# A change to a kernel

A Trainium2 kernel in Tile. Each change is traced through the code before it is run; then its result is given, and at the end why.

## The inputs

From the reference program:

~~~python
D_MODEL = 1024
BATCH = 1
SEQ = 1024
DEPTH = 2
RNN_WIDTH = 1024
RNN_BLOCKS = 16
RNN_CONV = 4
LRU_C = 8.0
NSA_HEADS = 16
NSA_KV_HEADS = 4
HEAD_DIM = 64
GQA_REP = NSA_HEADS // NSA_KV_HEADS
CMP_BLOCK = 32
CMP_STRIDE = 16
CMP_HIDDEN = 128
SLC_BLOCK = 64
SLC_TOPK = 4
WINDOW = 256
Q_CHUNK = 64
FORCE_BONUS = 1.0e4
ROPE_THETA = 500000.0
ROPE_DIM = HEAD_DIM // 4
SC_WIDTH = D_MODEL
SC_CONV = 3
D_FF = 2816
FFN_CONV = 3
EPS = 1e-6
NEG = -1e30
AB_SPLITS = (RNN_WIDTH, RNN_WIDTH, NSA_HEADS * HEAD_DIM) + (NSA_KV_HEADS * HEAD_DIM,) * 6 + (3 * NSA_HEADS,)
AB_IN = sum(AB_SPLITS)
AB_MIX = RNN_WIDTH + NSA_HEADS * HEAD_DIM
kernel_name = 'hybrid_rglru_nsa_shortconv_trunk'
~~~

The reference program's inputs, by name, type and shape:

~~~text
x: float32 [1, 1024, 1024]
c: float32 [1, 1024]
mod_w: float32 [2, 1024, 6144]
mod_b: float32 [2, 6144]
norm_mix_pre: float32 [2, 1024]
norm_mix_post: float32 [2, 1024]
norm_ffn_pre: float32 [2, 1024]
norm_ffn_post: float32 [2, 1024]
ab_w_in: float32 [1, 1024, 4656]
ab_conv_w: float32 [1, 4, 1024]
ab_conv_b: float32 [1, 1024]
lru_w_r: float32 [1, 16, 64, 64]
lru_b_r: float32 [1, 1024]
lru_w_i: float32 [1, 16, 64, 64]
lru_b_i: float32 [1, 1024]
lru_lam: float32 [1, 1024]
cmp_pe_k: float32 [1, 32, 64]
cmp_pe_v: float32 [1, 32, 64]
cmp_wk1: float32 [1, 2048, 128]
cmp_wk2: float32 [1, 128, 64]
cmp_wv1: float32 [1, 2048, 128]
cmp_wv2: float32 [1, 128, 64]
ab_w_out: float32 [1, 2048, 1024]
sc_w_in: float32 [1, 1024, 3072]
sc_conv_w: float32 [1, 3, 1024]
sc_conv_b: float32 [1, 1024]
sc_w_out: float32 [1, 1024, 1024]
ffn_w_gate: float32 [2, 1024, 2816]
ffn_w_up: float32 [2, 1024, 2816]
ffn_conv_w: float32 [2, 3, 2816]
ffn_conv_b: float32 [2, 2816]
ffn_w_down: float32 [2, 2816, 1024]
~~~

## The kernel

This version passes the check below. Parts that the changes do not touch are left out, as marked.

~~~python
import math
from contextlib import ExitStack
import itertools
import numpy as np
import concourse.bass as bass
import concourse.tile as tile
from concourse import mybir
from concourse._compat import with_exitstack
import concourse._compat as _compat
def _warn_once_fixed(msg, *args, **kwargs):
    kwargs.pop("level", None)
    pass
_compat.warn_once_per_call_stack = _warn_once_fixed
_compat.log.warn_once_per_call_stack = _warn_once_fixed
try:
    import concourse.bass as _b
    _b.log.warn_once_per_call_stack = _warn_once_fixed
except Exception:
    pass
FT = mybir.dt.float32
FR = mybir.dt.float32r
BF = mybir.dt.bfloat16
AF = mybir.ActivationFunctionType
OP = mybir.AluOpType
AX = mybir.AxisListType
PSUM = bass.MemoryType.PSUM
DRAM = bass.MemoryType.DRAM
T = 1024
D = 1024
NT = 8
NH = 16
NG = 4
HD = 64
FF = 2816
NF = FF // 128
NCMP = 64
NBLK = 16
NEG = -1e30
LRU_C = 8.0
EPS = 1e-6
def _col_layout():
    lay, off = {}, 0
    for name, n in (("c", 8), ("mod_b0", 48), ("mod_b1", 48),
                    ("mix_pre0", 8), ("mix_pre1", 8), ("mix_post0", 8), ("mix_post1", 8),
                    ("ffn_pre0", 8), ("ffn_pre1", 8), ("ffn_post0", 8), ("ffn_post1", 8),
                    ("ab_cw", 32), ("ab_cb", 8), ("b_r", 8), ("b_i", 8), ("lam", 8),
                    ("pe_k", 16), ("pe_v", 16), ("sc_cw", 24), ("sc_cb", 8),
                    ("ffn_cw0", 66), ("ffn_cw1", 66), ("ffn_cb0", 22), ("ffn_cb1", 22),
                    ("ident", 128), ("wk2", 128), ("wv2", 64),
                    ("tkc", 96), ("rst", 96), ("cmask", 512), ("win", 384)):
        lay[name] = (off, n)
        off += n
    return lay, off
COL, NCOL = _col_layout()
N_SMALL, N_MID = COL["wk2"][0], COL["win"][0]
def _unit_order():
    order = []
    def mod(i, *vs):
        return [("mod", i, v, k) for v in vs for k in range(8)]
    for k in range(8):
        order += [("modk", k, h) for h in range(2)]
        order += [("ab", j) for j, after in zip((24, 25, 36), (0, 1, 2)) if after == k]
    later = mod(0, 2, 4, 3)
    ab = [("ab", 28), ("ab", 29), ("k1", 0), ("k1", 1)]
    ab += [("ab", j) for j in (26, 27, 32)] + [("v1", 0), ("v1", 1)]
    ab += [("ab", j) for j in (33, 16, 17, 18, 19, 20, 21, 22, 23, 34, 35)]
    ab += [("ab", 0), ("ab", 8)]
    for j in range(7):
        ab += [("ab", j + 1), ("lru", j), ("ab", 9 + j)]
    ab += [("lru", 7), ("ab", 30), ("ab", 31)]
    for n, u in enumerate(ab):
        order.append(u)
        if u[0] == "ab" and later and n > 0:
            order.append(later.pop(0))
    order.extend(later)
    for g in range(4):
        order += [("abo", 2 * g), ("abo", 2 * g + 1), ("abo", 8 + 2 * g), ("abo", 9 + 2 * g)]
    def ffn(i, mods):
        for c in range(NF // 2 + 1):
            if c < NF // 2:
                for f in (2 * c, 2 * c + 1):
                    order.extend([("fg", i, f), ("fu", i, f)])
                    if mods and f > 1:
                        order.append(mods.pop(0))
            if c == NF // 2:
                order.extend(mods)
                order.extend(("fd", i, f) for f in range(NF - 4, NF))
            elif 0 < c < NF // 2 - 1:
                order.extend([("fd", i, 2 * c - 2), ("fd", i, 2 * c - 1)])
                if mods:
                    order.append(mods.pop(0))
    ffn(0, mod(0, 5) + mod(1, 1, 0))
    mods = mod(1, 2, 4, 3)
    for c in range(5):
        if c < 4:
            for j in (2 * c, 2 * c + 1):
                for k in (1, 2, 0):
                    order.append(("sc", 8 * k + j))
                    if mods:
                        order.append(mods.pop(0))
        if c in (1, 2):
            order.extend([("sco", 2 * c - 2), ("sco", 2 * c - 1)])
        if c == 4:
            order.extend(("sco", j) for j in range(4, 8))
    ffn(1, mod(1, 5))
    return order
UNITS = _unit_order()
GATES = ("ab", 36)
N_FIRST = 19
def _is_raw(u):
    return u[0] in ("mod", "modk", "lru")
def _is_mod(u):
    return u[0] == "mod"
class K:
    def __init__(self, ctx, tc, aps, stop_after=None, dbg=None):
        self.ctx, self.tc, self.nc = ctx, tc, tc.nc
        self.aps = aps
        self.stop_after = stop_after
        self.dbg = dbg or {}
    def pool(self, name, bufs=1, **kw):
        return self.tc.tile_pool(name=name, bufs=bufs, reuse_waits="tile", **kw)
    def col(self, name, j=0, n=1):
        o = COL[name][0] + j
        return self.colt[:, o:o + n]
    def pool_sub(self, out, a, b):
        self.nc.gpsimd.tensor_tensor(out, a, b, op=OP.subtract)
    def pool_add(self, out, a, b):
        self.nc.gpsimd.tensor_tensor(out, a, b, op=OP.add)
    def w_init(self, ns, nw):
        self.ns, self.nw = ns, nw
        self.w_next = 0
        self.w_st, self.w_hl = {}, {}
        self.w_dma_n, self.w_cap = 0, len(UNITS)
        self.w_done = set()
        self.w_split_n = 0
        self.w_used = set()
        self.mod_due = []
    def w_first(self, i):
        return i < N_FIRST and i % (self.n0 + self.ns) < self.n0
    def w_room(self):
        i = self.w_dma_n
        same = [k for k in range(i) if self.w_first(k) == self.w_first(i)]
        n = self.n0 if self.w_first(i) else self.ns
        return len(same) < n or same[-n] in self.w_done
    def w_pump(self, ahead):
        upto = min(len(UNITS), self.w_next + ahead)
        while True:
            moved = False
            while self.w_dma_n < min(len(UNITS), self.w_cap) and self.w_room():
                i = self.w_dma_n
                if self.w_first(i):
                    st = self.p_w0.tile([128, 1024], FT, name="w_st0", bufs=self.n0)
                else:
                    st = self.p_w.tile([128, 1024], FT, name="w_st", bufs=self.ns)
                n = 256 if UNITS[i][0] == "lru" else 1024
                self.nc.sync.dma_start(st[:, :n], self.aps["wu"][i][:, :n])
                self.w_st[i] = st
                self.w_dma_n += 1
                moved = True
            while self.w_split_n < upto and self.w_split_n < self.w_dma_n:
                i = self.w_split_n
                if _is_raw(UNITS[i]):
                    self.w_split_n += 1
                    moved = True
                    continue
                prev = [k for k in range(i) if not _is_raw(UNITS[k])]
                if len(prev) >= self.nw and prev[-self.nw] not in self.w_used:
                    break
                hi = self.p_w.tile([128, 1024], FR, name="w_hi", bufs=self.nw)
                lo = self.p_w.tile([128, 1024], FR, name="w_lo", bufs=self.nw)
                st = self.w_st.pop(i)
                if UNITS[i] == GATES:
                    h3, s3 = (x.rearrange("p (k n) -> p k n", n=128) for x in (hi, st))
                    self.nc.scalar.copy(h3[:, :, :64], s3[:, :, :64])
                    self.pool_sub(h3[:, :, 64:], s3[:, :, :64], h3[:, :, :64].bitcast(FT))
                    self.w_hl[i] = h3
                    self.w_done.add(i)
                    self.w_split_n += 1
                    moved = True
                    continue
                self.nc.scalar.copy(hi, st)
                for c in (slice(0, 512), slice(512, 1024)):
                    self.pool_sub(lo[:, c], st[:, c], hi[:, c].bitcast(FT))
                self.w_hl[i] = (hi.rearrange("p (k n) -> p k n", n=128), lo.rearrange("p (k n) -> p k n", n=128))
                self.w_done.add(i)
                self.w_split_n += 1
                moved = True
            if not moved:
                return
    def w_get(self, want, ahead=3):
        i = self.w_next
        assert UNITS[i] == want, (UNITS[i], want)
        self.w_pump(1)
        self.w_next += 1
        self.w_pump(ahead)
        if _is_raw(UNITS[i]):
            return i, self.w_st[i]
        assert i in self.w_hl, (i, want)
        return i, self.w_hl[i]
    def w_free(self, i, pump=0):
        if _is_raw(UNITS[i]):
            self.w_done.add(i)
            self.w_st.pop(i)
        else:
            self.w_hl.pop(i)
        self.w_used.add(i)
        if pump:
            self.w_pump(pump)
    def mod_unit(self, i, v, k):
        nc = self.nc
        ui, st = self.w_get(("mod", i, v, k))
        if k == 0:
            self.macc = self.new_macc(v)
            nc.vector.tensor_scalar(self.macc, st, self.cact[:, 0:1], None, op0=OP.mult)
        else:
            nc.vector.scalar_tensor_tensor(self.macc, st, self.cact[:, k:k + 1], self.macc, op0=OP.mult, op1=OP.add)
        self.w_free(ui)
        if k == 7:
            macc = self.macc
            def columns():
                m = self.psbig().rearrange("p a (b n) -> p (a b) n", n=128)
                for j in range(8):
                    nc.tensor.transpose(m[:, j, :], macc[:, j * 128:(j + 1) * 128], self.ident)
                mc = self.modc[:, i, v * 8:v * 8 + 8]
                nc.vector.tensor_reduce(mc, m, axis=AX.X, op=OP.add)
                nc.vector.tensor_tensor(mc, mc, self.col(f"mod_b{i}", v * 8, 8), op=OP.add)
            self.mod_due.append(columns)
    def mods_here(self, limit=99):
        n = 0
        while n < limit and self.w_next < len(UNITS) and _is_mod(UNITS[self.w_next]):
            self.mod_unit(*UNITS[self.w_next][1:])
            n += 1
            if n % 8 == 5 and self.mod_due:
                self.mod_due.pop()()
        if self.mod_due:
            self.mod_due.pop()()
    def mod_col(self, gain, i, v):
        c = self.p_sm.tile([128, 8], FT, name="rowc", bufs=2)
        self.nc.vector.scalar_tensor_tensor(c, self.modc[:, i, v * 8:v * 8 + 8], 1.0, self.col(gain, 0, 8), op0=OP.add, op1=OP.mult)
        return c
    def row(self, out, gain, i, v):
        nc = self.nc
        c = self.mod_col(gain, i, v)
        for h in range(2):
            ps = self.ps1()
            for k in range(4):
                nc.tensor.transpose(ps[:, k * 128:(k + 1) * 128], c[:, 4 * h + k:4 * h + k + 1].to_broadcast([128, 128]), self.ident)
            nc.scalar.copy(out[:, h * 512:(h + 1) * 512], ps)
    def rstd(self, x, junk):
        nc = self.nc
        v = self.p_sm.tile([128, 1], FT, name="rs_v", bufs=8)
        nc.scalar.activation(junk, x, AF.Square, accum_out=v)
        nc.vector.tensor_scalar(v, v, 1.0 / D, EPS, op0=OP.mult, op1=OP.add)
        r = self.p_sm.tile([128, 1], FT, name="rs_r", bufs=8)
        nc.gpsimd.tensor_tensor(r, v, self.mhalf, op=OP.pow)
        return r
    def bnd1(self, tt, rowG, src, dst, x, last=False):
        nc = self.nc
        s = slice(tt * 128, (tt + 1) * 128)
        nc.sync.dma_start(x, src[s, :])
        y = self.y[:, tt, :]
        r = self.rstd(y, self.junk())
        nc.vector.tensor_tensor(y, y, rowG, op=OP.mult)
        nc.vector.scalar_tensor_tensor(x, y, r, x, op0=OP.mult, op1=OP.add)
        nc.sync.dma_start(dst[s, :], x)
        if not last:
            r = self.rstd(x, self.junk())
            nc.scalar.activation(y, x, AF.Copy, scale=r)
        return r
    def hold(self, ws, r):
        t = self.p_sm.tile([128, 1], FT, name="hold", bufs=2)
        for hi, lo in ws:
            self.nc.gpsimd.tensor_tensor(t, hi[:, 0, 0:1].bitcast(FT), r, op=OP.mult)
    def to_h(self, src, half, A, B, tmp, ks=range(8)):
        nc = self.nc
        s = slice(half * 512, (half + 1) * 512)
        for k in ks:
            ps = self.ps1()
            for q in range(4):
                nc.tensor.transpose(ps[:, q * 128:(q + 1) * 128], src(4 * half + q)[:, k * 128:(k + 1) * 128], self.ident)
            hf = tmp()
            nc.vector.tensor_scalar(hf, ps, A[:, k:k + 1], B[:, k:k + 1], op0=OP.mult, op1=OP.add)
# ... lines 283 to 287 left out
    def proj(self, w, ps, m=128, halves=(0, 1)):
        hi, lo = w
        n = 0
        for k in range(8):
            for st, mv in ((hi, self.hh), (hi, self.hl), (lo, self.hh)):
                for h in halves:
                    self.nc.tensor.matmul(ps[:m, h, :], st[:, k, :m], mv[:, k, h * 512:(h + 1) * 512],
                                          start=(n == 0), stop=(n == 23))
                n += 1
    def down(self, tt, ws, acts, ps):
        n, last = 0, 3 * len(ws) - 1
        s = slice(tt * 128, (tt + 1) * 128)
        for (ah, al), (hi, lo) in zip(acts, ws):
            for st, mv in ((ah, hi), (ah, lo), (al, hi)):
                for h in range(2):
                    self.nc.tensor.matmul(ps[:, h, :], st[:, s], mv[:, 4 * h:4 * h + 4, :],
                                          start=(n == 0), stop=(n == last))
                n += 1
    def y_add(self, tt, ps):
        nc = self.nc
        y = self.y[:, tt, :]
        p = ps.rearrange("p a b -> p (a b)")
        if tt in self.y_has:
            nc.vector.tensor_tensor(y, p, y, op=OP.add)
        else:
            nc.scalar.copy(y, p)
            self.y_has.add(tt)
    def split(self, hi, lo, x, eng="pool", act=True):
        if act:
            self.nc.scalar.copy(hi, x)
        else:
            self.nc.vector.tensor_copy(hi, x)
        if eng == "pool":
            self.pool_sub(lo, x, hi.bitcast(FT))
        else:
            self.nc.vector.tensor_tensor(lo, x, hi.bitcast(FT), op=OP.subtract)
    def run(self):
        nc, tc, ctx, aps = self.nc, self.tc, self.ctx, self.aps
        self.p_c = ctx.enter_context(tc.tile_pool(name="const", bufs=1))
        self.p_sm = ctx.enter_context(tc.tile_pool(name="small", bufs=2))
        self.p_w = ctx.enter_context(tc.tile_pool(name="w", bufs=4))
        self.p_d = ctx.enter_context(tc.tile_pool(name="dram", bufs=1, space=DRAM))
        self.colt = self.p_c.tile([128, N_SMALL], FT, name="colt")
# ... lines 331 to 333 left out
        self.win = self.p_c.tile([128, 384], FT, name="win")
        o = COL["win"][0]
        nc.sync.dma_start(self.win, aps["cols"][:, o:o + 384])
        self.mhalf = self.p_c.tile([128, 1], FT, name="mhalf")
        nc.vector.memset(self.mhalf, -0.5)
        self.modc = self.p_c.tile([128, 2, 48], FT, name="modc")
        self.cact = self.p_c.tile([128, 8], FT, name="cact")
        nc.scalar.activation(self.cact, self.col("c", 0, 8), AF.Silu)
        self.w_init(3, 5)
        self.d_x = [self.p_d.tile([T, D], FT, name=f"d_x{i}") for i in range(3)]
        self.d_q = self.p_d.tile([NH, 2, HD, T], FT, name="d_q")
        self.d_k = self.p_d.tile([2, NG, 2, HD, T], FT, name="d_k")
        self.d_v = self.p_d.tile([2, NG, 128, NT * 2 * HD], FT, name="d_v")
        self.d_pg = self.p_d.tile([NG, NT, 128, 4, NCMP], FT, name="d_pg")
        self.d_rn = self.p_d.tile([8, 128, 2, T], FT, name="d_rn")
# ... lines 349 to 352 left out
        self.y = p_y.tile([128, NT, D], FT, name="y")
# ... lines 354 to 361 left out
    def mixer_ab_in(self, es, es_kv):
# ... lines 363 to 366 left out
        self.vcmp = p_ac.tile([128, NG, 2, HD], FR, name="vcmp")
        self.gates = p_ac.tile([128, NT, 48], FT, name="gates")
        self.sel = p_ac.tile([128, NG, NT, NBLK], FT, name="sel")
        self.psbig = lambda: p_ps.tile([128, 2, 512], FT, name="mm")
        self.ps1 = lambda: p_ps.tile([128, 2, 512], FT, name="mm")[:, 0, :]
        self.hh = p_h.tile([128, 8, T], FR, name="hh")
        self.hl = p_h.tile([128, 8, T], FR, name="hl")
        flat = lambda ps: ps.rearrange("p a b -> p (a b)")
        two = ("t1", "t2")
        mkbig = lambda p, two: lambda name, dt=FT: p.tile([128, 1024], dt, name=name, bufs=2 if name in two else 1)
        with self.pool("wkA0") as p:
            xs = []
            xt = p.tile([128, 8, T], FT, name="xt")
            self.new_macc = lambda v: self.p_sm.tile([128, D], FT, name="macc", bufs=1)
            self.p_w0, self.n0 = p, 4
            caps = (0,0,1,2,2,2,2,2)
            for tt in range(NT):
                xs.append(p.tile([128, D], FT, name="xs", bufs=5))
                nc.sync.dma_start(xs[tt], aps["x"][tt * 128:(tt + 1) * 128, :])
                self.w_cap = caps[tt]
                self.w_pump(0)
# ... lines 388 to 391 left out
            A = p.tile([128, 8], FT, name="A0")
# ... lines 393 to 395 left out
            def x_tile(tt):
                x = xs[tt]
                r = self.rstd(x, self.hl[:, tt, :])
                if tt < 5:
                    nc.gpsimd.tensor_scalar(x, x, r, 0.0, op0=OP.mult, op1=OP.add)
                else:
                    nc.vector.tensor_scalar(x, x, r, None, op0=OP.mult)
                psf = xps[tt % 3].rearrange("p a (b n) -> p (a b) n", n=128)
                for k in range(8):
                    nc.tensor.transpose(psf[:, k, :], x[:, k * 128:(k + 1) * 128], self.ident)
                nc.scalar.copy(xt[:, :, tt * 128:(tt + 1) * 128], psf)
            def mod_k(k, h, ui, w):
                st = w.rearrange("p (k n) -> p k n", n=256)
                if h == 0:
                    mas[k] = p.tile([128, 2, 2, 128], FT, name="ma", bufs=4)
# ... lines 411 to 430 left out
            def h_k(k):
                sc, sh = A[:, k:k + 1], self.modc[:, 0, k:k + 1]
                hf = p.tile([128, D], FT, name="xs", bufs=5)
                nc.scalar.activation(self.hh[:, k, :], xt[:, k, :], AF.Identity, scale=sc, bias=sh)
                nc.scalar.activation(hf, xt[:, k, :], AF.Identity, scale=sc, bias=sh)
                for s in (slice(0, 512), slice(512, 1024)):
                    self.pool_sub(self.hl[:, k, s], hf[:, s], self.hh[:, k, s].bitcast(FT))
                ks.append(k)
                for want in opened:
                    part(want, k)
            def part(want, k):
                w, ps = opened[want][1:]
                if want == GATES:
                    parts = ((w, self.hh, 128), (w, self.hl, 64))[::1 if k < 7 else -1]
                else:
                    parts = ((w[0], self.hh, 128), (w[1], self.hh, 128), (w[0], self.hl, 128))
                for n, (st, mv, m) in enumerate(parts):
                    for h in range(2):
                        nc.tensor.matmul(ps[:m, h, :], st[:, k, :m], mv[:, k, h * 512:(h + 1) * 512],
                                         start=(k == 0 and n == 0), stop=(k == 7 and n == len(parts) - 1))
            def next_unit():
                u = UNITS[self.w_next]
                ui, w = self.w_get(u, 1)
                if u[0] == "modk":
                    mod_k(u[1], u[2], ui, w)
                else:
                    opened[u] = (ui, w, self.psbig())
                    for k in ks:
                        part(u, k)
# ... lines 460 to 469 left out
        sp8 = p_ac.tile([128, 2, 8], FT, name="sp8")
        spt = p_ac.tile([128, 6, 8], FT, name="spt")
# ... lines 472 to 490 left out
        colt2 = p.tile([128, N_MID - N_SMALL], FT, name="colt2")
        nc.sync.dma_start(colt2, aps["cols"][:, N_SMALL:N_MID])
        def col2(name):
            o, n = COL[name]
            return colt2[:, o - N_SMALL:o - N_SMALL + n]
        due = []
        seq = itertools.count()
        def later(n, f):
            due.append((self.tick + n, next(seq), f))
        def run_due():
            now = sorted(d for d in due if d[0] <= self.tick)
            for d in now:
                due.remove(d)
            for d in now:
                d[2]()
        self.tick = 0
        def unit(want, m=128):
            ui, w = self.w_get(want)
            ps = self.psbig()
            self.proj(w, ps, m)
            self.w_free(ui)
            return ps
        def step():
            self.tick += 1
            run_due()
            self.mods_here()
        KCW = T + 16
        es_r = ExitStack()
        kcp = es_r.enter_context(self.pool("kc"))
        bdk = [p.tile([128, NG, 128], FR, name=f"bdk{b}") for b in range(2)]
        vcmp = self.vcmp
        z = p.tile([128, 128], FT, name="z")
# ... lines 523 to 526 left out
        for nm in ("wk2", "wv2"):
            n = COL[nm][1]
            hi, lo = p.tile([128, n], FR, name=nm + "h"), p.tile([128, n], FR, name=nm + "l")
# ... lines 530 to 532 left out
        def kc_unit(b, t):
            if t == 0:
                kcs[b] = []
                for e in range(2):
                    x = kcp.tile([128, NG, KCW], FR, name=f"kc{e}")
# ... lines 538 to 545 left out
            for s in range(2):
                for o in range(2):
                    src = flat(ps)[64 * s:64 * s + 64, o:]
                    r = slice(64 * o, 64 * o + 64)
                    g = 2 * t + s
                    nc.scalar.copy(hi[r, g, :T - o], src)
                    nc.vector.tensor_tensor(lo[r, g, :T - o], src, hi[r, g, :T - o].bitcast(FT), op=OP.subtract)
            step()
        def compress(b):
            kc = kcs[b]
            us = [self.w_get(("k1" if b == 0 else "v1", i)) for i in range(2)]
            ps = self.psbig()
            hid = ps[:, 0, 0:256]
            ba = p.tile([128, 128], FT, name="cba")
            nc.vector.memset(ba, 0.0)
            n = 0
            for lp in range(16):
                hi, lo = us[lp // 8][1]
                mv = [x[:, :, 2 * lp:2 * lp + 1009:16] for x in kc]
                for st, m in ((hi, mv[0]), (hi, mv[1]), (lo, mv[0])):
# ... lines 566 to 568 left out
            for lp in range(16):
                for st in us[lp // 8][1]:
                    nc.vector.scalar_tensor_tensor(ba, st[:, lp % 8, :].bitcast(FT), pe[:, lp:lp + 1], ba, op0=OP.mult, op1=OP.add)
            nc.tensor.transpose(ps[:, 1, 0:128], ba, self.ident)
            for u in us:
                self.w_free(u[0])
            bs = p.tile([128, 1], FT, name="cbias")
# ... lines 576 to 578 left out
            gh, gl_ = p.tile([128, 256], FR, name="cgh"), p.tile([128, 256], FR, name="cgl")
# ... lines 580 to 603 left out
        def k_unit(b, t):
            ps = unit(("ab", (28 if b == 0 else 32) + t))
            hi, lo = big("t1", FR), big("t2", FR)
            nc.scalar.copy(hi, flat(ps))
            nc.vector.tensor_tensor(lo, flat(ps), hi.bitcast(FT), op=OP.subtract)
            for e, x in enumerate((hi, lo)):
                for s in range(2):
                    nc.sync.dma_start(self.d_k[b, 2 * t + s, e], x[64 * s:64 * s + 64].bitcast(FT))
            step()
# ... lines 613 to 621 left out
        def gates_t():
            ps = self.psbig()
            for tt in range(NT):
                nc.tensor.transpose(ps[:, 0, tt * 64:(tt + 1) * 64], gl[:64, tt * 128:(tt + 1) * 128], self.ident[:64, :64])
            nc.scalar.copy(gates, ps[:, 0, :].rearrange("p (t c) -> p t c", c=64)[:, :, :48])
# ... lines 627 to 641 left out
        cs = rp.tile([128, 2, T], FT, name="cs")
        nc.sync.dma_start(cs, aps["rope"])
        def rope(rows, n):
            xs = []
            for x in range(2):
                a = rp.tile([128, T], FT, name=f"ra{x}")
                b = rp.tile([128, T], FT, name="ru")
                nc.sync.dma_start(a[:n], rows(x, 0))
                nc.sync.dma_start(b[:n], rows(x, 1))
                self.pool_add(a[:n], a[:n], b[:n])
                xs.append(a)
            c, s = cs[:n, 0], cs[:n, 1]
            for x in range(2):
                t = rp.tile([128, T], FT, name="rt")
                u = rp.tile([128, T], FT, name="ru")
                nc.vector.tensor_tensor(t[:n], xs[x][:n], c, op=OP.mult)
                nc.vector.tensor_tensor(u[:n], xs[1 - x][:n], s, op=OP.mult)
                nc.vector.tensor_tensor(t[:n], t[:n], u[:n], op=OP.subtract if x == 0 else OP.add)
                hi = rp.tile([128, T], FR, name="rh")
                lo = rp.tile([128, T], FR, name="rl")
# ... lines 662 to 668 left out
        def q_cmp(j, qh, ql):
# ... lines 670 to 678 left out
            def trans():
# ... lines 680 to 688 left out
                mx = p.tile([128, 16], FT, name="cmx")
# ... lines 690 to 693 left out
                sr = p.tile([128, 16], FT, name="csr")
# ... lines 695 to 698 left out
                if j % 2 == 0:
                    imps[g] = p.tile([128, NT, NCMP + 4], FT, name="imp")
# ... lines 701 to 706 left out
                nc.gpsimd.tensor_tensor(pg.rearrange("p (t s n) -> p t s n", t=NT, s=2), s4,
                                        g4[:, :, :, None].to_broadcast([128, NT, 2, NCMP]), op=OP.mult)
                dst = self.d_pg[g, :, :, 2 * (j % 2):2 * (j % 2) + 2, :].rearrange("t p s n -> p t (s n)")
                nc.sync.dma_start(dst, pg.rearrange("p (t n) -> p t n", t=NT))
                if j % 2 == 1:
                    topk(g)
            later(1, trans)
        def topk(g):
            im = imps[g]
            n = NT - 2
            s = p.tile([128, 5, n, NBLK], FT, name="tk")
            m8 = p.tile([128, n, 8], FT, name="tkm")
            c = p.tile([128, 2, n], FT, name="tkn")
# ... lines 720 to 747 left out
        def flush():
            while due:
                self.tick += 1
                run_due()
        later(2, lambda: rope(lambda x, e: self.d_q[:, e, 8 * x:8 * x + 8, :], 128))
        def v_unit(b, t, vt, mk_vx):
            ps = unit(("ab", (30 if b == 0 else 34) + t))
            nc.scalar.copy(vt, flat(ps))
            def v_t():
                ps = self.psbig()
                psf = ps.rearrange("p a (b n) -> p (a b) n", n=128)
                for tt in range(NT):
                    nc.tensor.transpose(psf[:, tt, :], vt[:, tt * 128:(tt + 1) * 128], self.ident)
                src = psf.rearrange("p t (g d) -> p g t d", g=2)
                for gg in range(2):
                    vx = mk_vx().rearrange("p (t e d) -> p t e d", t=NT, e=2)
                    nc.scalar.copy(vx[:, :, 0, :], src[:, gg])
                    nc.vector.tensor_tensor(vx[:, :, 1, :], src[:, gg], vx[:, :, 0, :].bitcast(FT), op=OP.subtract)
                    nc.sync.dma_start(self.d_v[b, 2 * t + gg], vx.rearrange("p t e d -> p (t e d)").bitcast(FT))
            later(2-b, v_t)
# ... lines 768 to 777 left out
        def conv(j):
            ps = unit(("ab", j))
            X = flat(ps)
            xc = big("t1")
            cw = lambda k: self.col("ab_cw", k * 8 + j)
            nc.scalar.activation(xc, X, AF.Identity, scale=cw(3), bias=self.col("ab_cb", j))
            for s in (1, 2, 3):
                nc.vector.scalar_tensor_tensor(xc[:, s:], X[:, :T - s], cw(3 - s), xc[:, s:], op0=OP.mult, op1=OP.add)
            xh, xl = big("t2", FR), big("t3", FR)
            self.split(xh, xl, xc)
            step()
            return xc, xh, xl
        def gate(j):
            ps = unit(("ab", 8 + j))
            gg = big("t4")
            nc.scalar.activation(gg, flat(ps), AF.Gelu_apprx_tanh)
            step()
            return gg
        def rnn(j, xc, xh, xl, gg):
            ui, bd = self.w_get(("lru", j))
            bh, bl = p.tile([128, 256], FR, name="bdh", bufs=1), p.tile([128, 256], FR, name="bdl", bufs=1)
# ... lines 799 to 826 left out
            nc.sync.dma_start(self.d_rn[j, :, 1, :], yl.bitcast(FT))
        nxt = conv(0), gate(0)
        for j in range(7):
            (x, gg), x1 = nxt, conv(j + 1)
            rnn(j, *x, gg)
            nxt = x1, gate(j + 1)
        rnn(7, *nxt[0], nxt[1])
        vxs = iter(("t4","t1","t1","t5"))
        v_unit(0, 0, big("t2"), lambda: big(next(vxs), FR))
# ... lines 836 to 839 left out
    def att_first(self):
        p = self.p_kv
        self.KV = {}
        self.load_k(0)
        self.order = [(g, qt) for g in range(NG) for qt in ((0, 4, 1, 5, 2, 6, 3, 7) if g < NG - 1 else (0, 4, 5, 1, 6, 2, 7, 3))]
        self.first = self.unit_load(*self.order[0])
    def load_k(self, g):
        ks = []
        for b in range(2):
            t = self.p_kv.tile([128, 2, T], FT, name=f"k{b}", bufs=2 if b == 0 else 1)
            for s in range(2):
                self.nc.sync.dma_start(t[64 * s:64 * s + 64], self.d_k[b, g].rearrange("e d t -> d e t"))
            ks.append(t.bitcast(FR))
        self.KV[g] = [ks, None]
    def load_v(self, g):
        vs = []
        for b in range(2):
            t = self.p_kv.tile([128, NT, 2, HD], FT, name=f"v{b}", bufs=1)
            self.nc.sync.dma_start(t.rearrange("p t e d -> p (t e d)"), self.d_v[b, g])
            vs.append(t.bitcast(FR))
        self.KV[g][1] = vs
    def unit_load(self, g, qt):
        nc, p = self.nc, self.p_kv
        nk = 128 * (qt + 1)
        q = p.tile([128, 4, 128], FT, name="q", bufs=2)
        nc.sync.dma_start(q, self.d_q[4 * g:4 * g + 4, :, :, qt * 128:(qt + 1) * 128].rearrange("h e d t -> (e d) h t"))
        pg = p.tile([128, 4, NCMP], FT, name="pg", bufs=2)
        nc.sync.dma_start(pg, self.d_pg[g, qt])
        return {"g": g, "qt": qt, "q": q.bitcast(FR), "pg": pg, "nk": nk}
    def attention(self, es):
# ... lines 870 to 876 left out
        self.junk = lambda: p2.tile([128, D], BF, name="junk")
        mk_pb = lambda: p2.tile([128, 1024], FT, name="pb", bufs=4)
        mk_ol = lambda: p2.tile([64, 4, 128], FT, name="ol", bufs=1)
        mk_of = lambda: p2.tile([128, 2, 128], FT, name="of", bufs=1)
        mk_oc = lambda: p2.tile([128, 2, 2, 128], FR, name="oc", bufs=2)
        for f in (mk_pb, self.junk, mk_ol, mk_of, mk_oc):
            f()
        p2.tile([128, 512], FT, name="dummy", bufs=1)
        self.ps1 = lambda: p_dn.tile([128, 512], FT, name="dn")
# ... lines 886 to 889 left out
        def y_half(tt, h, ps):
            y = self.y[:, tt, h * 512:(h + 1) * 512]
            if (tt, h) in self.y_has:
                nc.vector.tensor_tensor(y, ps, y, op=OP.add)
            else:
                nc.scalar.copy(y, ps)
                self.y_has.add((tt, h))
        def down_half(tt, h, ws, ah, al, s):
            ps = p_dn.tile([128, 512], FT, name="dn")
            n, last = 0, 3 * len(ws) - 1
            for f, (hi, lo) in enumerate(ws):
                for st, mv in ((ah, hi), (ah, lo), (al, hi)):
                    nc.tensor.matmul(ps, st[:, f, s], mv[:, 4 * h:4 * h + 4, :], start=(n == 0), stop=(n == last))
                    n += 1
            y_half(tt, h, ps)
        rn = {}
        def rn_load(c, tt):
            t = p.tile([128, 2, 2, 128], FT, name="rn", bufs=3)
            for f in range(2):
                nc.sync.dma_start(t[:, f], self.d_rn[2 * c + f, :, :, tt * 128:(tt + 1) * 128])
            rn[c, tt] = t.bitcast(FR)
        def filler(c, ws):
            tts = [qt for _, qt in self.order[8 * c:8 * c + 8]]
            rn_load(c, tts[0])
            for n, tt in enumerate(tts):
                if n < 7:
                    rn_load(c, tts[n + 1])
                t = rn.pop((c, tt))
                for h in range(2):
                    yield lambda h=h, t=t, tt=tt: down_half(tt, h, ws, t[:, :, 0, :], t[:, :, 1, :], slice(0, 128))
        def score_steps(st):
            g, qt, nk, q = (st[k] for k in ("g", "qt", "nk", "q"))
            bt = p.tile([128, T], FT, name="bt", bufs=1)
# ... lines 923 to 930 left out
            for hp in range(2):
                mx = p.tile([128, 2, 4], FT, name="mx", bufs=3)
                sm = p.tile([128, 2, 2], FT, name="sm", bufs=3)
                for hh in range(2):
                    h = 2 * hp + hh
                    P = mk_pb() if qt >= 4 else p.tile([128, 512], FT, name="ps", bufs=4)
                    W = p.tile([128, 384], FT, name="pw", bufs=8)
                    st["P"].append(P)
                    st["W"].append(W)
                    def scores(h=h, hh=hh, P=P, W=W, mx=mx, sm=sm):
                        prev = -3e38
                        for c0 in range(0, nk, 512):
                            n = min(512, nk - c0)
                            ps = p_s.tile([128, 512], FT, name="s")
# ... lines 945 to 950 left out
                        ps = p_s.tile([128, 512], FT, name="s")
# ... lines 952 to 962 left out
                def norm(hp=hp, sm=sm):
                    nc.vector.reciprocal(sm, sm)
                    nc.vector.tensor_tensor(sm, sm, gates[:, qt, 4 * g + 2 * hp:4 * g + 2 * hp + 2, 1:3], op=OP.mult)
                    for hh in range(2):
                        P, W = st["P"][2 * hp + hh], st["W"][2 * hp + hh]
                        nc.gpsimd.tensor_scalar(P[:, :nk], P[:, :nk], sm[:, hh, 0:1], 0.0, op0=OP.mult, op1=OP.add)
                        nc.gpsimd.tensor_scalar(W[:, :nw], W[:, :nw], sm[:, hh, 1:2], 0.0, op0=OP.mult, op1=OP.add)
                norm()
        def pv_steps(st):
# ... lines 972 to 976 left out
            O = p_o.tile([128, 4, 128], FT, name="o")
            last = len(items) - 1
            def tr(n):
                kind, k = items[n]
                ps = p_t.tile([128, 4, 128], FT, name="t")
                m = 64 if kind == "c" else 128
                for h in range(4):
                    if kind == "c":
                        src = pg[:, h, :]
                    elif kind == "s":
                        src = st["P"][h][:, k * 128:(k + 1) * 128]
                    else:
                        src = st["W"][h][:, k * 128 - w0:k * 128 - w0 + 128]
                    nc.tensor.transpose(ps[:m, h, :], src, self.ident)
                hi = p2.tile([128, 4, 128], FR, name="pth", bufs=3)
                nc.scalar.copy(hi[:m], ps[:m])
                if kind == "c":
                    nc.vector.tensor_tensor(hi[m:], ps[:m], hi[:m].bitcast(FT), op=OP.subtract)
                    tiles[n] = (hi, None)
                else:
                    lo = p2.tile([128, 4, 128], FR, name="ptl", bufs=3)
                    nc.vector.tensor_tensor(lo, ps, hi.bitcast(FT), op=OP.subtract)
                    tiles[n] = (hi, lo)
            def pv(n):
                kind, k = items[n]
                hi, lo = tiles.pop(n)
                if kind == "c":
                    v = self.vcmp[:, g]
                else:
                    v = vs[0 if kind == "s" else 1][:, k]
                if lo is not None:
                    nc.tensor.matmul(O[:64], v[:, 0, :], lo, start=False, stop=False)
                nc.tensor.matmul(O, v, hi, start=(n == 0), stop=(n == last))
            tr(0)
            yield
            for n in range(len(items)):
                if n + 1 < len(items):
                    tr(n + 1)
                pv(n)
                yield
            ol = mk_ol()
            nc.scalar.copy(ol, O[64:])
            of = mk_of()
            oc = mk_oc()
            for s in range(2):
                nc.vector.tensor_tensor(of[64 * s:64 * s + 64], O[:64, s:4:2, :], ol[:, s:4:2, :], op=OP.add)
            nc.scalar.copy(oc[:, 0], of)
            nc.vector.tensor_tensor(oc[:, 1], of, oc[:, 0].bitcast(FT), op=OP.subtract)
            st["oc"] = oc
            yield
        units = self.order
        wsr, wsa = {}, {}
        fill = {}
        def group_w(g):
            a = [self.w_get(("abo", 2 * g + i), 1) for i in range(2)]
            b = [self.w_get(("abo", 8 + 2 * g + i), 1) for i in range(2)]
            wsr[g], wsa[g] = a, b
            fill[g] = filler(g, [x[1] for x in a])
        cur = self.first
        for _ in score_steps_run(score_steps(cur)):
            pass
        for n, (g, qt) in enumerate(units):
            if n % 8 == 0:
                if n:
                    for x in wsr[g - 1] + wsa[g - 1]:
                        self.w_free(x[0])
                group_w(g)
            nxt = None
            sc = iter(())
            if n + 1 < len(units):
                if units[n + 1][0] != g:
                    load_k(g + 1)
                nxt = unit_load(*units[n + 1])
                sc = score_steps(nxt)
                if units[n + 1][0] != g:
                    load_v(g + 1)
            pvs = pv_steps(cur)
            npv = len(range(cur["qt"] + 1)) + 2 + min(3, cur["qt"] + 1) + 1
            ns, nf = 5, 2
            done_s = done_f = 0
            k = 0
            for _ in pvs:
                k += 1
                while done_s < ns and done_s * npv <= k * ns:
                    f = next(sc, None)
                    if f:
                        f()
                    done_s += 1
                while done_f < nf and (done_f + 1) * npv <= (k + 1) * nf:
                    f = next(fill[g], None)
                    if f:
                        f()
                    done_f += 1
            for f in sc:
                f()
            ws = [x[1] for x in wsa[g]]
            oc = cur["oc"]
            for h in range(2):
                down_half(qt, h, ws, oc[:, 0], oc[:, 1], slice(0, 128))
            if g == NG - 1:
                if n % 8 == 0:
                    rowG = self.p_sm.tile([128, D], FT, name="macc", bufs=1)
                    self.row(rowG, "mix_post0", 0, 2)
                    bx = self.p_kv.tile([128, 2, T], FT, name="k0", bufs=2)
                r = self.bnd1(qt, rowG, aps["x"], self.d_x[0], bx[:, n % 2, :])
            cur = nxt
        self.hold([u[1] for u in (wsr[NG - 1] + wsa[NG - 1])[1:]], r)
        for x in wsr[NG - 1] + wsa[NG - 1]:
            self.w_free(x[0])
    def rest(self, es):
        nc, tc, aps = self.nc, self.tc, self.aps
        p_ps = es.enter_context(self.pool("psF", 4, space=PSUM))
        p_h = es.enter_context(self.pool("hF"))
        p = es.enter_context(self.pool("wkF"))
        self.psbig = lambda: p_ps.tile([128, 2, 512], FT, name="mm")
        self.ps1 = lambda: p_ps.tile([128, 2, 512], FT, name="mm")[:, 0, :]
        self.hh = p_h.tile([128, 8, T], FR, name="hh")
        self.hl = p_h.tile([128, 8, T], FR, name="hl")
        flat = lambda ps: ps.rearrange("p a b -> p (a b)")
        big = lambda name, bufs=1, dt=FT: p.tile([128, 1024], dt, name=name, bufs=bufs)
        self.junk = lambda: p.tile([128, D], BF, name="junk")
        atile = lambda: (p.tile([128, 2, T], FR, name="ah", bufs=2), p.tile([128, 2, T], FR, name="al", bufs=2))
        def bnd2(i, gain, v_sc, v_sh, half, tmp, ks=range(8)):
            A, B = self.mod_col(gain, i, v_sc), self.modc[:, i, v_sh * 8:v_sh * 8 + 8]
            self.to_h(lambda tt: self.y[:, tt, :], half, A, B, tmp, ks)
        def chunk(kind, acts):
            us = [self.w_get(u) for u in kind]
            self.mods_here()
            for tt in range(NT):
                ps = self.psbig()
                self.down(tt, [u[1] for u in us], acts, ps)
                self.y_add(tt, ps)
            for u in us:
                self.w_free(u[0])
        pre = {}
        def pre_half(wants, half):
            for u in wants:
                self.mods_here()
                ui, w = self.w_get(u, 1)
                ps = self.psbig()
                self.proj(w, ps, halves=(half,))
                pre[u] = (ui, w, ps, 1 - half)
        def unit(want):
            if want in pre:
                ui, w, ps, half = pre.pop(want)
                self.proj(w, ps, halves=(half,))
            else:
                ui, w = self.w_get(want)
                ps = self.psbig()
                self.proj(w, ps)
            self.w_free(ui)
            return ps
        def last_chunk(kind, acts, i, gain, v, src, dst, nxt, wants=()):
            us = [self.w_get(u) for u in kind]
            rowG = self.p_sm.tile([128, D], FT, name="macc", bufs=1)
            self.row(rowG, gain, i, v)
            xs = [big("acc", 2), big("acc", 2), big("m", 2)]
            tm = big("m", 2)
            cnt = [0]
            def tmp():
                cnt[0] += 1
                return tm[:, 512 * (cnt[0] % 2):512 * (cnt[0] % 2) + 512]
            for tt in range(NT):
                ps = self.psbig()
                self.down(tt, [u[1] for u in us], acts, ps)
                self.y_add(tt, ps)
                self.bnd1(tt, rowG, src, dst, xs[tt % 3], nxt is None)
                if nxt and tt > 4:
                    bnd2(*nxt, 0, tmp, (range(0), range(0, 3), range(3, 8))[tt - 5])
            for u in us:
                self.w_free(u[0])
            if nxt:
                pre_half(wants, 0)
                bnd2(*nxt, 1, tmp)
        def gate_up(i, f):
            return unit(("fg", i, f)), unit(("fu", i, f))
        def gate_post(i, f, psg, psu, ah, al):
            X = flat(psg)
            acc = big("acc", 2)
            cw = lambda k: self.col(f"ffn_cw{i}", k * NF + f)
            nc.scalar.activation(acc, X, AF.Identity, scale=cw(2), bias=self.col(f"ffn_cb{i}", f))
            for s in (1, 2):
                nc.vector.scalar_tensor_tensor(acc[:, s:], X[:, :T - s], cw(2 - s), acc[:, s:], op0=OP.mult, op1=OP.add)
            nc.scalar.activation(acc, acc, AF.Silu)
            m = big("m", 2)
            nc.vector.tensor_tensor(m, acc, flat(psu), op=OP.mult)
            self.split(ah[:, f % 2], al[:, f % 2], m)
        def ffn(i, tail):
            self.y_has = set()
            acts = []
            for c in range(NF // 2):
                ah, al = atile()
                for e in range(2):
                    f = 2 * c + e
                    psg, psu = gate_up(i, f)
                    gate_post(i, f, psg, psu, ah, al)
                    acts.append((ah[:, e], al[:, e]))
                    self.mods_here()
                if 0 < c < NF // 2 - 1:
                    chunk([("fd", i, 2 * c - 2 + e) for e in range(2)], acts[:2])
                    acts = acts[2:]
            last_chunk([("fd", i, f) for f in range(NF - 4, NF)], acts, *tail)
        tmp = lambda: big("m", 2)[:, :512]
        bnd2(0, "ffn_pre0", 4, 3, 1, tmp)
        pre_half([("fg", 0, 0), ("fu", 0, 0)], 1)
        bnd2(0, "ffn_pre0", 4, 3, 0, tmp)
        ffn(0, (0, "ffn_post0", 5, self.d_x[0], self.d_x[1], (1, "mix_pre1", 1, 0), [("sc", 8), ("sc", 16)]))
        self.y_has = set()
        acts = []
        for c in range(4):
            ah, al = atile()
            for e in range(2):
                j = 2 * c + e
                pss = {}
                for k in (1, 2, 0):
                    pss[k] = unit(("sc", 8 * k + j))
                    if k == 2:
                        v, mv = big("acc", 2), big("m", 2)
                        nc.scalar.copy(v, flat(pss[2]))
                        nc.vector.tensor_tensor(mv, flat(pss[1]), v, op=OP.mult)
                        acc = big("acc", 2)
                        cw = lambda k: self.col("sc_cw", k * 8 + j)
                        nc.scalar.activation(acc, mv, AF.Identity, scale=cw(2), bias=self.col("sc_cb", j))
                        for s in (1, 2):
                            nc.vector.scalar_tensor_tensor(acc[:, s:], mv[:, :T - s], cw(2 - s), acc[:, s:], op0=OP.mult, op1=OP.add)
                    if k == 0:
                        m = big("m", 2)
                        nc.vector.tensor_tensor(m, acc, flat(pss[0]), op=OP.mult)
                        self.split(ah[:, e], al[:, e], m)
                    self.mods_here(1)
                acts.append((ah[:, e], al[:, e]))
            if c in (1, 2):
                chunk([("sco", 2 * c - 2 + e) for e in range(2)], acts[:2])
                acts = acts[2:]
        self.mods_here()
        last_chunk([("sco", j) for j in range(4, 8)], acts, 1, "mix_post1", 2, self.d_x[1], self.d_x[2], (1, "ffn_pre1", 4, 3),
                   [("fg", 1, 0), ("fu", 1, 0)])
        ffn(1, (1, "ffn_post1", 5, self.d_x[2], aps["out"], None))
def score_steps_run(it):
    for f in it:
        f()
        yield
@with_exitstack
def trunk_kernel(ctx, tc, aps, stop_after=None, dbg=None):
    K(ctx, tc, aps, stop_after, dbg).run()
def _cols_of(v):
    v = np.asarray(v, np.float32)
    return v.reshape(-1, 128).T
def host_arrays(inp):
    f = lambda k: np.asarray(inp[k], np.float32)
    cols = np.zeros((128, NCOL), np.float32)
    def put(name, a):
        o, n = COL[name]
        cols[:, o:o + n] = a
    put("c", _cols_of(f("c")[0]))
    for i in range(2):
        put(f"mod_b{i}", _cols_of(f("mod_b")[i]))
        for a, b in (("mix_pre", "norm_mix_pre"), ("mix_post", "norm_mix_post"),
                     ("ffn_pre", "norm_ffn_pre"), ("ffn_post", "norm_ffn_post")):
            put(f"{a}{i}", _cols_of(f(b)[i]))
        put(f"ffn_cw{i}", np.concatenate([_cols_of(f("ffn_conv_w")[i, k]) for k in range(3)], 1))
        put(f"ffn_cb{i}", _cols_of(f("ffn_conv_b")[i]))
    put("ab_cw", np.concatenate([_cols_of(f("ab_conv_w")[0, k]) for k in range(4)], 1))
    put("ab_cb", _cols_of(f("ab_conv_b")[0]))
    put("b_r", _cols_of(f("lru_b_r")[0]))
    put("b_i", _cols_of(f("lru_b_i")[0]))
    put("lam", _cols_of(f("lru_lam")[0]))
    put("pe_k", _cols_of(f("cmp_pe_k")[0]))
    put("pe_v", _cols_of(f("cmp_pe_v")[0]))
    put("sc_cw", np.concatenate([_cols_of(f("sc_conv_w")[0, k]) for k in range(3)], 1))
    put("sc_cb", _cols_of(f("sc_conv_b")[0]))
    put("wk2", np.concatenate([f("cmp_wk2")[0]] * 2, 1))
    put("wv2", f("cmp_wv2")[0])
    put("ident", np.eye(128, dtype=np.float32))
    q = np.arange(128)[:, None]
    k = np.arange(384)[None, :] - 256
    put("win", np.where((k <= q) & (k > q - 256), 0.0, NEG))
    t = (np.arange(NT)[None, :, None] * 128 + np.arange(128)[:, None, None])
    n = np.arange(NCMP)[None, None, :]
    put("cmask", np.where(16 * n + 31 <= t, 0.0, NEG).reshape(128, -1))
    b = np.arange(NBLK)[None, None, :]
    tkc = np.where((b == 0) | (b == t // 64), 1.0e4, 0.0) + np.where(b * 64 <= t, 0.0, NEG)
    put("tkc", tkc[:, 2:].reshape(128, -1))
    put("rst", np.broadcast_to(np.where(np.arange(96) % 16 == 0, 0.0, 1.0), (128, 96)))
    j = np.arange(128) % 8
    inv = np.power(np.float32(500000.0), -(j.astype(np.float32)) / np.float32(8)).astype(np.float32)
    ang = (np.arange(T, dtype=np.float32)[None, :] * inv[:, None]).astype(np.float32)
    rope = np.stack([np.cos(ang), np.sin(ang)], 1).astype(np.float32)
    wr, wi = f("lru_w_r")[0], f("lru_w_i")[0]
    lru = np.zeros((8, 128, 256), np.float32)
    for s in range(2):
        r = slice(64 * s, 64 * s + 64)
        lru[:, r, 64 * s:64 * s + 64] = wr[s::2]
        lru[:, r, 128 + 64 * s:192 + 64 * s] = wi[s::2]
    ab = f("ab_w_in")[0]
    ab = np.concatenate([ab, np.zeros((D, 4736 - ab.shape[1]), np.float32)], 1)
    srcs = {"ab": ab, "sc": f("sc_w_in")[0]}
    rows = {"abo": f("ab_w_out")[0], "sco": f("sc_w_out")[0]}
    mw, fg, fu, fd = f("mod_w"), f("ffn_w_gate"), f("ffn_w_up"), f("ffn_w_down")
    k1 = {"k1": f("cmp_wk1")[0], "v1": f("cmp_wv1")[0]}
    wu = np.empty((len(UNITS), 128, 1024), np.float32)
    ktile = lambda w, n: w[:, n * 128:(n + 1) * 128].reshape(8, 128, 128).transpose(1, 0, 2).reshape(128, 1024)
    for i, u in enumerate(UNITS):
        if u[0] == "lru":
            wu[i] = 0
            wu[i, :, :256] = lru[u[1]]
        elif u[0] in srcs:
            wu[i] = ktile(srcs[u[0]], u[1])
        elif u[0] in rows:
            wu[i] = rows[u[0]][u[1] * 128:(u[1] + 1) * 128]
        elif u[0] in k1:
            wu[i] = ktile(k1[u[0]][u[1] * 1024:(u[1] + 1) * 1024], 0)
        elif u[0] == "modk":
            w = mw[0][u[2] * 512:(u[2] + 1) * 512, :2048].reshape(4, 128, 2, 8, 128)[:, :, :, u[1]]
            wu[i] = w.transpose(1, 0, 2, 3).reshape(128, 1024)
        elif u[0] == "mod":
            wu[i] = mw[u[1]][u[3] * 128:(u[3] + 1) * 128, u[2] * 1024:(u[2] + 1) * 1024]
        elif u[0] == "fd":
            wu[i] = fd[u[1]][u[2] * 128:(u[2] + 1) * 128]
        else:
            wu[i] = ktile((fg if u[0] == "fg" else fu)[u[1]], u[2])
    return {"x": np.ascontiguousarray(f("x")[0]), "cols": cols, "rope": rope, "wu": wu}
def kernel(**inputs):
    import concourse.bacc as _bacc
    import concourse.tile as _tile
# ... lines 1302 to 1304 left out
    for name, a in host_arrays(inputs).items():
        arrays[f"in_{name}_dram"] = a
        aps[name] = nc.dram_tensor(f"in_{name}_dram", a.shape, mybir.dt.from_np(a.dtype), kind="ExternalInput").ap()
    aps["out"] = nc.dram_tensor("out_0_dram", (T, D), FT, kind="ExternalOutput").ap()
# ... lines 1309 to 1313 left out
~~~

## The check

Each version is built for the chip and then run in the instruction-level simulator with its race detector on. The run must end, and the outputs must be finite and agree with the reference within bounds. A version can fail by a data race, a semaphore race, a deadlock, NaN or inf, wrong values, a read of memory that it has not written, or a refusal by the build. The simulator fills memory that was never written with NaN and refuses most reads of bytes that still belong to an earlier tile. Tile gives a tile its slot at its first write; tiles of one tag take their slots in the order in which the code first writes them, while other ready work may be reordered; a deadlock over slots is found when the kernel is built. The race detector takes semaphore waits and drains, with what follows from them, as order. Queue order serves between TensorE's matmuls and transposes, except in the row-tile case below; on another engine it does not order a compute instruction's write after an earlier compute instruction's read, whatever the distance. It also counts as data races, when nothing orders them, two engines on one PSUM bank and 32-partition quadrant, reads included; two matmuls from different row tiles of one tiling mode into one bank and quadrant; and two Pool instructions in which different Q7 cores both read or both write the same 16 partitions, the cores being counted from each operand's start partition. A wait on an engine's compute instruction covers its earlier compute instructions. Most reads of SBUF or PSUM bytes last written under another tensor's name are refused, padding included.

## Change 1, to the kernel above

~~~diff
--- before.py
+++ after.py
@@ -96,7 +96,7 @@
             for j in (2 * c, 2 * c + 1):
                 for k in (1, 2, 0):
                     order.append(("sc", 8 * k + j))
-                    if mods:
+                    if mods and j > 0:
                         order.append(mods.pop(0))
         if c in (1, 2):
             order.extend([("sco", 2 * c - 2), ("sco", 2 * c - 1)])
~~~

### Trace

1. The diff has one hunk, in `_unit_order`, in the loop that lays out the shortconv units. `if mods:` becomes `if mods and j > 0:`, so no modulation unit is placed after the three `sc` units of j = 0. This touches the `UNITS` list, hence the `wu` array, the `w_st`/`w_hi`/`w_lo` ring and the modulation work that ends in `modc`. No tile shape, PSUM bank or explicit semaphore is edited.

2. Count of the list. `mods = mod(1, 2, 4, 3)` yields 3 × 8 = 24 entries: v=2 k 0..7, v=4 k 0..7, v=3 k 0..7. The loop over c = 0..3, two j each and three k each, appends 24 `sc` units. Before, each of them popped one entry and the list ended empty. Now j = 0 pops none and j = 1..7 pop 7 × 3 = 21. Left in `mods` are ("mod",1,3,5), ("mod",1,3,6) and ("mod",1,3,7).

3. Does a later line append the remainder, as `order.extend(later)` and `order.extend(mods)` do elsewhere? After the `if c == 4:` branch comes `ffn(1, mod(1, 5))`, which builds a fresh list; the function then returns `order`. The three entries are dropped.

4. Does the consumer stumble over the new order while the kernel is built? `pre_half` takes ("sc",8), where `mods_here()` finds no mod ahead, then ("sc",16). The main loop pops both from `pre`, each `mods_here(1)` seeing `sc` next, and takes ("sc",0). Then ("sc",9) is taken and its `mods_here(1)` consumes ("mod",1,2,0). Each later trip is one `sc`, one mod. After ("sc",7) comes ("mod",1,3,4), then ("sco",4). The assertion `UNITS[i] == want` holds throughout, and `host_arrays` sizes `wu` by `len(UNITS)`.

5. Can the denser `sc` run starve the five `w_hi`/`w_lo` slots? The four `fd` units of `last_chunk` plus a prefetched ("sc",8) fill five. ("sc",16) is held by `prev[-self.nw] not in self.w_used` until `self.w_free(u[0])` frees the first `fd`, which is emitted before `pre_half`. When ("sc",16) is fetched with ahead 1, only ("sc",0) is added: three live. Staging stays governed by `w_room`, whose predecessor must be in `w_done`. No cycle here.

6. Where do the columns land? The 8th mod now follows j = 3, k = 2 (formerly j = 2, k = 2), and the 16th follows j = 6, k = 1 (formerly j = 5, k = 1). Each is three `sc` units later, in the same phase of the `pss` use, so `psbig` pressure keeps its pattern. v=2 and v=4 are complete before `last_chunk` uses them.

7. v=3 of layer 1: k = 0 allocates `macc`, and k = 1..4 accumulate on VectorE. `if k == 7:` is never reached, so `columns` is not queued. That closure is the printed writer of `mc = self.modc[:, i, v * 8:v * 8 + 8]`, here `modc[:, 1, 24:32]`. The abandoned `macc` blocks nothing: its last access is the k = 4 update, after which `rowG` may take the tag's single slot.

8. Who reads those eight columns? The shortconv `last_chunk` receives `(1, "ffn_pre1", 4, 3)`, so `bnd2` sets `B = self.modc[:, 1, 24:32]` and `to_h` runs `nc.vector.tensor_scalar(hf, ps, A[:, k:k + 1], B[:, k:k + 1], op0=OP.mult, op1=OP.add)`. `modc` sits in the `const` pool, allocated once as `[128, 2, 48]`, and no printed line fills it as a whole. Parts of `run` are left out and are not guessed at. No earlier tile is shown owning those bytes, so the simulator's fill supplies NaN rather than a refusal for stale ownership.

9. Propagation: the Trainium skill's VectorE page describes a [P, 1] operand as read per partition and converted like a stream element, with fp32 arithmetic. Adding a NaN bias therefore makes all of `hf` NaN. From there `hh`, `hl`, the `fg`/`fu` projections of layer 1 and `out` follow.

10. Forecast: the build and its unit assertions should go through, and no new race or slot cycle appears. The deciding fault is certain on every schedule: the FFN shift of layer 1 is never computed, and its never-written columns enter `to_h`. The cause is an unwritten read; with memory filled by NaN it should be met as NaN, first in `hf`.

Verdict before the run: it produces NaN or inf (chance of passing: 2 in 100).

### Result

The version read memory that it had not written, or went out of bounds.

~~~text
RuntimeError: Attempt to read data for sbuf tensor modc_72 (id: 9) accessed memory that's uninitialized
~~~

## Trying a fix

Steps 2, 3, 7 and 8 found this fault. The message's uninitialized SBUF tensor modc_72 (id: 9) is `modc`, whose columns `modc[:, 1, 24:32]` lose their writer. A repair must append the three leftover entries where `mods_here()` consumes them before `last_chunk`.

~~~diff
--- before.py
+++ after.py
@@ -102,4 +102,5 @@
             order.extend([("sco", 2 * c - 2), ("sco", 2 * c - 1)])
         if c == 4:
+            order.extend(mods)
             order.extend(("sco", j) for j in range(4, 8))
     ffn(1, mod(1, 5))
~~~

The three remaining entries follow ("mod",1,3,4) and precede ("sco",4). The unlimited `self.mods_here()` before `last_chunk` takes them, reaches k = 7 and runs `columns`, so all 24 entries are consumed and `modc[:, 1, 24:32]` is written before `bnd2`. The new risk is three raw units in a row through the three `w_st` slots; each is freed after its own use, and `ffn(0)` already has such runs. The j = 0 gap stays. Chance of passing: 95 in 100.

The patched version passed the check.

The run confirms that all 24 entries are consumed and the eight columns written; on a chip the patched version was not run. The patch cures the fault and keeps the j = 0 gap, giving up only the spacing of the last three entries. "three raw units in a row" counts one too few: ("mod",1,3,4) stands directly before the three, so four raw units follow one another. "`ffn(0)` already has such runs" is false: its 24 entries are popped one at a time by c = 8, leaving none for its `extend`. "must append" overstates: the unlimited `mods_here()` in `pre_half` could take entries too.

## Why change 1 failed

The deciding rule is the check's own: a VectorE read of SBUF memory that was never written fails at the read. Before the change, one slot per entry protected these lines: the list ran empty exactly at the last slot, so no trailing `extend` was needed. A chip would be harmed too (not run): by the code the FFN shift of layer 1 is never computed, so whatever SBUF holds is added.

The trace in hindsight. The forecast missed the reported outcome, although the trace reached the true cause. Steps 2, 3, 7 and 8 decided it.

Step 8 rules out only a refusal "for stale ownership", and none came; but it expected the fill to pass on as NaN, while the message shows the read of `modc` itself refused as uninitialized. Step 10 is false in "it should be met as NaN, first in `hf`": the run stopped at the operand, before any NaN result was reported. Step 9's propagation was therefore never reached.

Step 8 left the omitted part of `run` open; the pass of the patched version, which only puts the three entries back, bears out that these columns lacked their printed writer. The failing run also got past the build, as steps 4 and 5 expected.

To carry over. When an edit thins the slots that drain a work list, count slots against entries, check for a trailing `extend`, and follow any dropped last entry to the write it triggers. Expect the simulator to refuse a VectorE read of a never-written SBUF tile slice itself, before NaN shows downstream.
